# A change to a kernel

A Trainium2 kernel in Tile. Each change is traced through the code before it is run; then its result is given, and at the end why.

## The inputs

From the reference program:

~~~python
D_MODEL = 1024
BATCH = 1
SEQ = 512
DEPTH = 1
GRID_W = 64
NA_HEADS = 8
NA_HEAD_DIM = 64
NA_WIN_H_MAX = 8
NA_WIN_W = 16
NA_WIDTH = NA_HEADS * NA_HEAD_DIM
MLA_HEADS = 8
MLA_Q_RANK = 384
MLA_KV_RANK = 256
MLA_NOPE_DIM = 64
MLA_ROPE_DIM = 32
MLA_V_DIM = 64
MLA_WIDTH = MLA_HEADS * MLA_V_DIM
ROPE_BASE = 10000.0
Q_BLOCK = 128
MIX_WIDTH = NA_WIDTH + MLA_WIDTH
IN_PROJ_WIDTH = 3 * NA_WIDTH + MLA_Q_RANK + MLA_KV_RANK + MLA_ROPE_DIM
PEER_HEADS = 8
PEER_N_KEYS = 128
PEER_N_EXPERTS = PEER_N_KEYS * PEER_N_KEYS
PEER_KEY_DIM = 256
PEER_TOPK = 16
PEER_CHUNK = 128
PLE_DIM = 256
DN_ALPHA = float((2 * DEPTH) ** 0.25)
DN_BETA = float((8 * DEPTH) ** -0.25)
LN_EPS = 1e-5
kernel_name = "hybrid_na_mla_peer_deepnorm_block"
_drawn_inputs = setup_inputs
def setup_inputs(seed: int = 0) -> dict:
    key = jax.random.key(seed)
    ks = jax.random.split(key, 24)
    f32 = jnp.float32
    nrm = lambda k, shape, sc: jax.random.normal(k, shape, f32) * sc
    D = D_MODEL
    qd = MLA_NOPE_DIM + MLA_ROPE_DIM
    return {
        "x": nrm(ks[0], (BATCH, SEQ, D), 1.0),
        "p": nrm(ks[1], (DEPTH, BATCH, SEQ, PLE_DIM), 1.0),
        "emb_ln_g": 1.0 + nrm(ks[2], (D,), 0.02),
        "emb_ln_b": nrm(ks[3], (D,), 0.02),
        "w_in": nrm(ks[4], (DEPTH, D, IN_PROJ_WIDTH), D ** -0.5),
        "mla_q_norm_g": 1.0 + nrm(ks[5], (DEPTH, MLA_Q_RANK), 0.02),
        "mla_kv_norm_g": 1.0 + nrm(ks[6], (DEPTH, MLA_KV_RANK), 0.02),
        "w_uq": nrm(ks[7], (DEPTH, MLA_Q_RANK, MLA_HEADS * qd), MLA_Q_RANK ** -0.5),
        "w_ukv": nrm(ks[8], (DEPTH, MLA_KV_RANK, MLA_HEADS * (MLA_NOPE_DIM + MLA_V_DIM)), MLA_KV_RANK ** -0.5),
        "na_rpb": nrm(ks[9], (DEPTH, NA_HEADS, 2 * NA_WIN_H_MAX - 1, 2 * NA_WIN_W - 1), 0.5),
        "w_o": nrm(ks[10], (DEPTH, MIX_WIDTH, D), MIX_WIDTH ** -0.5 * DN_BETA),
        "ln1_g": 1.0 + nrm(ks[11], (DEPTH, D), 0.02),
        "ln1_b": nrm(ks[12], (DEPTH, D), 0.02),
        "peer_w_q": nrm(ks[13], (DEPTH, D, PEER_HEADS * PEER_KEY_DIM), D ** -0.5),
        "peer_sub_keys": nrm(ks[14], (DEPTH, 2, PEER_N_KEYS, PEER_KEY_DIM // 2), (PEER_KEY_DIM // 2) ** -0.5),
        "peer_u": nrm(ks[15], (DEPTH, PEER_N_EXPERTS, D), D ** -0.5),
        "peer_v": nrm(ks[16], (DEPTH, PEER_N_EXPERTS, D), DN_BETA * PEER_HEADS ** -0.5),
        "ple_w": nrm(ks[17], (DEPTH, PLE_DIM, D), PLE_DIM ** -0.5 * DN_BETA),
        "ple_gate_w": nrm(ks[18], (DEPTH, D, D), D ** -0.5),
        "ple_gate_b": nrm(ks[19], (DEPTH, D), 0.02),
        "ln2_g": 1.0 + nrm(ks[20], (DEPTH, D), 0.02),
        "ln2_b": nrm(ks[21], (DEPTH, D), 0.02),
    }
def setup_inputs(seed=0):
    import zlib
    import numpy as np
    out = dict(_drawn_inputs(seed))
    spreads = {}
    factors = {'mla_q_norm_g': 8.0,
     'mla_kv_norm_g': 8.0,
     'ple_gate_b': 28.182,
     'ln2_g': 8.746,
     'ln2_b': 8.128,
     'na_rpb': 4.672}
    for name, (base, spread) in spreads.items():
        noise = np.random.default_rng([zlib.crc32(name.encode()), seed]).standard_normal(out[name].shape)
        drawn = base * np.exp(spread * noise) if base else spread * noise
        out[name] = __import__('jax').numpy.asarray(drawn.astype(out[name].dtype))
    for name, factor in factors.items():
        out[name] = (out[name] * factor).astype(out[name].dtype)
    return out
~~~

## The kernel

This version passes the check below. Parts that the changes do not touch are left out, as marked.

~~~python
import math
from contextlib import ExitStack
import concourse.bass as bass
import concourse.tile as tile
from concourse import mybir
from concourse._compat import with_exitstack
from concourse.masks import make_identity
F32 = mybir.dt.float32
F32R = mybir.dt.float32r
I32 = mybir.dt.int32
F16 = mybir.dt.float16
U32 = mybir.dt.uint32
AF = mybir.ActivationFunctionType
OP = mybir.AluOpType
AX = mybir.AxisListType
PSUM = bass.MemoryType.PSUM
D = 1024
T = 512
GRID_W = 64
ROWS = 8
HEADS = 8
NK = 128
TOPK = 16
ALPHA = float(2.0 ** 0.25)
EPS = 1e-5
QD = 96
N_G = 128
N_D = T - N_G
# ... lines 29 to 34 stand in the diff
KEPT = 12
KEPT_K = 8
FIRST = 40
PACE = 1.1
AHEAD = 14.0
LAG = 6.0
BESIDE = 26
PRE = BESIDE
OWN = 1.2
OWN_G = 0.7
OWN_G_LATE = 4.0
SEAM = 7.0
WAIT = 8.4
OWN_LATE = 10.0
LATE = 0.57
OT = 8
OV = 5
W_SCALE = 32768.0
G_SPLIT = 1.0
OI_ACT = 2
SPLIT_OH, SPLIT_OJ = 1.0, 0.65
NEG = -1e30
NA_KEYS = 256
NA_FROM = (0, 64, 192, 256)
GATS = 8
NO_GATHER = 1
GE_AHEAD = 3
GES = 8
RAWS = 4
EARLY = 15
LAST_IN = {"gt1": 44, "bs0": 22, "bs1": 27}
LOW = -3.0e38
FEED_NA = 3.1
FEED_LAT = 1.1
GAP_SMALL, GAP_EDGE, GAP_SUMS, GAP_ROUTE = 96, 216, 128, 40
ROW_N = [TOPK // (a + 1) for a in range(TOPK)]
ROW_ST = [sum(ROW_N[:a]) for a in range(TOPK)]
N_CAND = sum(ROW_N)
@with_exitstack
def tile_encoder_layer(ctx: ExitStack, tc: tile.TileContext, A: dict, out: bass.AP):
    nc = tc.nc
    fixed = ctx.enter_context(tc.tile_pool(name="fixed", bufs=1))
    small = ctx.enter_context(tc.tile_pool(name="small", bufs=4))
    small.tile([128, GAP_SMALL], F32, name="gap", bufs=1)
    keep = ctx.enter_context(tc.tile_pool(name="keep", bufs=1))
    psH = ctx.enter_context(tc.tile_pool(name="psH", bufs=2, space=PSUM))
    wst = ctx.enter_context(tc.tile_pool(name="wst", bufs=2))
    dram = ctx.enter_context(tc.tile_pool(name="dram", bufs=1, space=bass.MemoryType.DRAM))
# ... lines 83 to 86 left out
    ple_dram = dram.tile([4, 128, D], F32, name="ple_dram")
# ... lines 88 to 92 left out
    def split(hi, lo, src, scale=None):
        if scale is None:
            cut = nc.scalar.copy(hi, src), nc.vector.tensor_tensor(lo, src, r32(hi), op=OP.subtract)
            for ins, prev in zip(cut, turned):
                tc.add_manual_dep(ins.ins, prev.ins.name, mybir.DependencyInfo(mybir.DependencyClass.NoSync,
                                                                               mybir.DependencyReason.DATA),
                                  reason="order")
            return cut
        else:
            nc.scalar.mul(hi, src, scale)
            nc.vector.scalar_tensor_tensor(lo, src, scale, r32(hi), op0=OP.mult, op1=OP.subtract)
    def stream(src, shape, scale=None):
        raw = wst.tile([128] + shape, F32, name="raw", bufs=3)
        nc.sync.dma_start(raw, src)
        hi = wst.tile([128] + shape, F32R, name="whi")
        lo = wst.tile([128] + shape, F32R, name="wlo")
        cut = split(hi, lo, raw, scale)
        return (hi, lo, cut[0]) if cut else (hi, lo)
# ... lines 111 to 119 left out
    def layer_norm(r, g, b, sums=None, scr=None):
# ... lines 121 to 130 left out
        else:
            neg = mu[:, 1:2]
            nc.vector.tensor_tensor(neg, sums[:, 0:1], sums[:, 1:2], op=OP.add)
            nc.vector.tensor_scalar(neg, neg, -1.0 / D, None, op0=OP.mult)
            sq = wst.tile([128, D], F32, name="raw", bufs=3) if scr is None else scr
            nc.scalar.activation(sq, r, AF.Square, bias=neg, accum_out=ss)
            nc.vector.tensor_scalar(ve, ss, 1.0 / D, EPS, op0=OP.mult, op1=OP.add)
# ... lines 138 to 145 left out
    def row_bcast(pool, src, name, bufs=1):
        t = pool.tile([128, D], F32, name=name, bufs=bufs)
        nc.sync.dma_start(t, bass.AP(tensor=src.tensor, offset=src.offset, ap=[[0, 128], [1, D]]))
        return t
    h = [keep.tile([128, D], F32, name=f"h_{c}") for c in range(4)]
    hTh = keep.tile([128, 2, 8, T // 2], F32R, name="hTh")
    hTl = keep.tile([128, 2, 8, T // 2], F32R, name="hTl")
# ... lines 153 to 156 left out
    def flat_of(t, i, n=1):
        return t.rearrange("p a b c -> p (a b c)")[:, i * T:(i + n) * T]
# ... lines 159 to 176 left out
    def transpose_to(dst_h, dst_l, src, c):
        for g in range(2):
# ... lines 179 to 184 left out
            cut = split(chunk_of(dst_h, ks, c), chunk_of(dst_l, ks, c), v)
        return cut
# ... lines 187 to 201 left out
    def run_heads(kinds, feeds, at_unit):
# ... lines 203 to 205 left out
        def step():
            while feeds:
                if next(feeds[0][1], feeds) is not feeds:
                    return True
                feeds.pop(0)
            return False
        for i in range(-2, len(ids) + 1):
            if i + 2 < len(ids):
                u = ids[i + 2]
                while feeds and feeds[0][0] <= 4 * u[0] + u[1] and step():
# ... lines 216 to 218 left out
            while fed >= 1:
                step()
                fed -= 1
            if 0 <= i < len(ids):
                kd, m, b, hh = ids[i]
                if kd:
                    pts[ids[i]] = transposed([probs.pop(ids[i])], kinds[kd][2])
                elif hh:
                    pts[kd, m, b] = transposed([probs.pop((kd, m, b, x)) for x in range(2)], kinds[kd][2])
            if i >= 2 and i % 2 == 0:
                kd, m, b, _ = ids[i - 1]
                if kd:
                    kinds[kd][1](m, b, [pts.pop((kd, m, b, hh)) for hh in range(2)])
                elif b % 2:
                    kinds[kd][1](m, b, [pts.pop((kd, m, x)) for x in (b - 1, b)])
            if i in at_unit:
                at_unit[i]()
        while step():
# ... lines 237 to 243 left out
    with tc.tile_pool(name="ln0", bufs=1, reuse_waits="tile") as ln0, \
# ... lines 245 to 247 left out
        def value_weight(kk):
            raw = wst.tile([128, 2, 512], F32, name="raw", bufs=3) if kk < 3 else ln0.tile([128, 2, 512], F32,
                                                                                         name="vraw3")
            nc.sync.dma_start(raw, A["w_in"][kk * 256:(kk + 1) * 256, 1024:1536].rearrange("(k p) n -> p k n", p=128))
            vraw.append(raw)
        vraw = []
        rows_in(0)
        wide = {n: ln0.tile([128, D], F32, name=n) for n in ("eg", "eb")}
        eg_row = ln0.tile([1, D], F32, name="egr")
        src = A["emb_ln_g"]
        nc.scalar.dma_start(eg_row, bass.AP(tensor=src.tensor, offset=src.offset, ap=[[0, 1], [1, D]]))
# ... lines 259 to 263 left out
        nc.sync.dma_start(wide["eb"], bass.AP(tensor=src.tensor, offset=src.offset, ap=[[0, 128], [1, D]]))
# ... lines 265 to 300 left out
        def norm_end(c):
            mu, ys = stats.pop(c)
# ... lines 303 to 306 left out
        def turn(c):
            out = []
            for g in range(2):
# ... lines 310 to 314 left out
                out.append((chunk_of(hTh, ks, c), chunk_of(hTl, ks, c), ps.rearrange("p (a b) -> p a b", b=128)))
            return out
        vps = {}
        def values(c, terms, ks, first=False, last=False):
            if c not in vps:
                vps[c] = ps_tile("pj")
            for k in ks:
                for x in terms:
                    nc.tensor.matmul(vps[c], chunk_of(hTl if x == "l" else hTh, k, c), (aTl if x == "w" else aTh)[:, k],
# ... lines 324 to 344 left out
        parts = turn(0)
        ple = ple_first(1)
        norm_begin(1)
        for x in parts:
            split(*x)
# ... lines 350 to 362 left out
        parts = turn(1)
        norm_begin(2)
        for x in parts:
            split(*x)
# ... lines 367 to 371 left out
        parts = turn(2)
        norm_begin(3)
        for x in parts:
            split(*x)
# ... lines 376 to 380 left out
        parts = turn(3)
        values(2, "l", range(8), last=True)
        for x in parts:
            split(*x)
# ... lines 385 to 395 left out
    def proj_steps(ps, w, m=128):
        for k in range(8):
            mm3(ps.rearrange("p (a b) -> p a b", a=2), (w[0][:, k, :m], w[1][:, k, :m]),
                (whole_of(hTh, k), whole_of(hTl, k)), k == 0, k == 7)
# ... lines 400 to 412 left out
    srcs.append(part_src(A["w_uv"], 0, 512, 2))
    for m in range(4):
        if m % 2 == 0:
            srcs.append(part_src(A["w_qr"], m // 2 * 256, 256, 3))
        srcs += [part_src(A["w_qn"], m * 128, 128, 3), part_src(A["w_uk"], m * 128, 128, 2)]
    ready = []
    def next_weight():
        w = ready.pop() if ready else stream(*srcs.pop(0))
        if srcs:
            ready.append(stream(*srcs.pop(0)))
        return w
    def latent_k(i, lat):
# ... lines 425 to 432 left out
        lat.append((cg, sq))
# ... lines 434 to 447 left out
    def latent_k_norm(lat):
# ... lines 449 to 455 left out
        for i, (cg, _) in enumerate(lat):
            nc.vector.tensor_tensor(cg, cg, bc, op=OP.mult)
            split(ckh[:, i, :], ckl[:, i, :], cg)
        yield
    sq_q = ip.tile([128, T], F32, name="sq_q", bufs=1)
    def latent_q(i):
# ... lines 462 to 464 left out
        split(cqh[:, i], cql[:, i], ps, gq[:, i:i + 1])
# ... lines 466 to 479 left out
    def rope_key():
# ... lines 481 to 488 left out
        split(krh, krl, kt)
# ... lines 490 to 495 left out
    def na_proj(m):
# ... lines 497 to 500 left out
        for hh in range(2):
            rows = slice(64 * hh, 64 * hh + 64)
            split(qh[rows, hh], ql[rows, hh], ps[rows], 0.125)
# ... lines 504 to 508 left out
        split(kh, kl, ps)
# ... lines 510 to 525 left out
    def na_product(m, b, pts):
# ... lines 527 to 536 left out
        if b == 3:
            split(aTh[:, m, :], aTl[:, m, :], na_pv.pop(m))
    kpar, qpar = {}, {}
    def latent_values():
        for par in range(2):
            for b in range(2):
                for j, store in ((0, kpar), (1, qpar)):
                    i = par * 4 + b * 2 + j
                    store[par, b] = (flat_of(hTh, i), flat_of(hTl, i))
# ... lines 546 to 567 left out
    def rope_q(r):
        w = next_weight()
        px, py = ps_tile("pj"), ps_tile("pj")
# ... lines 571 to 574 left out
        nc.vector.tensor_tensor(py, py, sinT, op=OP.mult)
        nc.vector.tensor_tensor(t1, t1, py, op=OP.add)
        split(qrh[r], qrl[r], t1)
# ... lines 578 to 581 left out
    def mla_proj(m):
# ... lines 583 to 595 left out
        for par in range(2):
# ... lines 597 to 602 left out
            for st, ps in ((qpar, psq), (kpar, psk)):
                split(st[par, b][0][rows], st[par, b][1][rows], ps[rows])
# ... lines 605 to 620 left out
    def mla_product(m, c, pts):
# ... lines 622 to 628 left out
        if c == 3:
            split(aTh[:, 4 + m, :], aTl[:, 4 + m, :], mla_pv.pop(m))
    def load_w2():
        for kk in range(4):
            raw = wst.tile([128, 2, 512], F32, name="raw", bufs=3)
            nc.sync.dma_start(raw, A["w_o"][kk * 256:(kk + 1) * 256, 512:1024].rearrange("(k p) n -> p k n", p=128))
            split(late_tiles["w2h"][:, 2 * kk:2 * kk + 2], late_tiles["w2l"][:, 2 * kk:2 * kk + 2], raw)
# ... lines 636 to 675 left out
    praw = wst.tile([128, 2, T], F32, name="raw", bufs=3)
    nc.sync.dma_start(praw, A["pT"].rearrange("(k p) t -> p k t", p=128))
    split(pTh, pTl, praw)
    ple_w = stream(A["ple_w"][:, 512:1024].rearrange("(k p) n -> p k n", p=128), [2, 512], scale=0.5)
    for c in range(4):
# ... lines 681 to 687 left out
        end_of_norm = transpose_to(hTh, hTl, h[c], c)
# ... lines 689 to 698 left out
    NGC, NDC = N_G // 128, N_D // 128
    NTG = N_D // GT
    u_rows, v_rows = A["u_rows"], A["v_rows"]
    ge_dram = dram.tile([SPILL, 128, N_U], F32, name="ge_dram")
    g_dram = dram.tile([NTG, 128, 128 * GT], F32, name="g_dram")
    pB = ctx.enter_context(tc.tile_pool(name="pB", bufs=1, reuse_waits="tile"))
    base = [pB.tile([128, D], F32, name=f"base_{c}") if c < NGC else h[c] for c in range(4)]
# ... lines 706 to 710 left out
    def expert_in(i):
# ... lines 712 to 714 left out
        for k in range(8):
            mm3(ps[:, :N_U], (u[0][:, k], u[1][:, k]), (hTh[:, 1, k, :], hTl[:, 1, k, :]), k == 0, k == 7)
# ... lines 717 to 723 left out
    pK = ctx.enter_context(tc.tile_pool(name="pK", bufs=1, reuse_waits="tile"))
# ... lines 725 to 750 left out
    h_s = rw.tile([128, D], F32, name="h_s")
    gb = rw.tile([128, D], F32, name="gb")
    for k in range(8):
        nc.gpsimd.tensor_tensor(whole[:, k, :], r32(hTh[:, 1, k, :]), r32(hTl[:, 1, k, :]), op=OP.add)
# ... lines 755 to 773 left out
    bs = [ctx.enter_context(tc.tile_pool(name="bs0", bufs=1, side="right", reuse_waits="tile")), bs1]
# ... lines 775 to 794 left out
    for g in range(16):
        if g == 6:
            tc.keep_in_program_order(nc.sync.dma_start(gb, bass.AP(
                tensor=A["gate_b"].tensor, offset=A["gate_b"].offset, ap=[[0, 128], [1, D]])))
            nc.sync.dma_start(h_s, h[NGC])
        if g == 1:
            turned.extend(end_of_norm)
# ... lines 802 to 808 left out
        if g < 2:
            first.append((w, ps))
            if g == 0:
                continue
            for lo in range(2):
                for w, ps in first:
                    for k in range(8):
                        mm3(ps[:, lo * 256:lo * 256 + 256], (w[0][:, k], w[1][:, k]),
                            (hTh[:, lo, k, :], hTl[:, lo, k, :]), k == 0, k == 7)
# ... lines 818 to 820 left out
        for k in range(8):
            mm3(ps.rearrange("p (a b) -> p a b", a=2), (w[0][:, k], w[1][:, k]), (whole_of(hTh, k), whole_of(hTl, k)),
# ... lines 823 to 825 left out
    rg = pR.enter_context(tc.tile_pool(name="rg", bufs=1, reuse_waits="tile"))
    rs = pR.enter_context(tc.tile_pool(name="rs", bufs=1, reuse_waits="tile"))
    def route(c, res):
# ... lines 829 to 835 left out
        while a < 16:
# ... lines 837 to 858 left out
        nc.vector.tensor_tensor(d1[:, 1:16], ix[:, 0, 1:16], ix[:, 0, 0:15], op=OP.subtract)
        wide = [128, 16, 16, 8]
        def by_row(x):
            return x.unsqueeze(2).to_broadcast(wide)
        def by_pick(x):
            return x.unsqueeze(1).to_broadcast(wide)
        def row_sum(m, x, out):
            p = bt.tile(wide, F16, name="oh_j")
            nc.vector.tensor_tensor(p, m, by_row(x), op=OP.mult)
            n = 8
            while n > 1:
                nc.vector.tensor_tensor(p[:, 0:n], p[:, 0:n], p[:, n:2 * n], op=OP.add)
                n //= 2
            nc.vector.tensor_tensor(out, p[:, 0], p[:, 1], op=OP.add)
        gone(3)
        m = bt.tile(wide, F16, name="oh_i")
        nc.vector.tensor_tensor(m, by_pick(at_c), by_row(start_c), op=OP.is_ge)
        yield 2.4
        e1 = rt.tile([128, 128], F32, name="e1" + own)
        gone(4)
        row_sum(m, d1, e1.rearrange("p (h k) -> p k h", k=16))
        yield 2.4
        nc.scalar.activation(gw, gw, AF.Exp)
        first_c = rt.tile([128, 16, 8], F16, name="first_c")
        gone(5)
        row_sum(m, dst_c, first_c)
        yield 2.4
        nc.vector.tensor_tensor(at_c, at_c, first_c, op=OP.subtract)
        gone(6)
        m = bt.tile(wide, F16, name="oh_i")
        nc.vector.tensor_tensor(m, by_pick(at_c), by_row(count_c), op=OP.is_equal)
        gs = rt.tile([128, 16], F32, name="gs")[:, 0:8]
        nc.vector.reduce_sum(gs, g3, axis=AX.X)
        nc.vector.reciprocal(gs, gs)
        nc.vector.tensor_tensor(g3, g3, gs.unsqueeze(2).to_broadcast([128, 8, 16]), op=OP.mult)
        yield 2.0
        e2 = rt.tile([128, 128], F32, name="e2" + own)
        row_sum(m, ix[:, 1], e2.rearrange("p (h k) -> p k h", k=16))
        if c < NGC:
            nc.vector.scalar_tensor_tensor(i_sel[:, c, :], e1, 128.0, e2, op0=OP.mult, op1=OP.add)
        res.extend((e1, e2, gw))
        yield 2.5
# ... lines 901 to 906 stand in the diff
        while due > 0:
            done = next(pe_work, 1e9)
            due -= done
        if due < -1e6:
            due = 0.0
    def build_g_split(c, e1, e2, gw):
        nonlocal due, nst
        ps = ps_tile("tr")
        for i, x in enumerate((e1, e2, gw)):
            nc.tensor.transpose(ps[:, i * 128:(i + 1) * 128], x, ident)
        due -= 0.35
        yield None
        e32 = bt.tile([128, 3, 128], F32, name="eT", bufs=1)
        ne = e32[:, 2]
        eT = e32[:, 0:2].rearrange("p a b -> p (a b)").bitcast(F16).rearrange("p (x g s t) -> p x g s t", x=2, s=2, t=OT)
        keys, wt = eT[:, 0], eT[:, 1]
        pairs = bt.tile([128, 128, 2], F16, name="ne", bufs=1)
        nc.vector.tensor_copy(keys.rearrange("p g s t -> p s g t"),
                              ps[:, 0:256].rearrange("p (s g t) -> p s g t", s=2, t=OT))
        w = ps[:, 256:384].rearrange("p (g t) -> p g t", t=OT)
        nc.scalar.mul(wt[:, :, 0], w, W_SCALE)
        nc.scalar.mul(ne, ps[:, 0:128], -1.0)
        nc.vector.tensor_copy(pairs, iota.unsqueeze(2).to_broadcast([128, 128, 2]))
        nc.vector.scalar_tensor_tensor(wt[:, :, 1], w, W_SCALE, wt[:, :, 0], op0=OP.mult, op1=OP.subtract)
        yield 1.2
        np_ = OT // 2
        def products(q, oh, oj):
            out = []
            for r in range(OT // 4):
                ps = ps_tile("tr")
                for i in range(4):
                    a, b = divmod(4 * r + i, 2)
                    for part in range(2):
                        nc.tensor.matmul(ps[:, i * 128:(i + 1) * 128], oj[:, part, a, :, b], oh[:, a, :, b],
                                         start=(part == 0), stop=(part == 1))
                out.append(ps)
            return out
        def leave(q, sums):
            nonlocal stage, nst
            if q * OT % GT == 0:
                gone(f"bs{nst % 2}")
                stage = bs[nst % 2].tile([128, 128, GT], F32, name="g_st")
                nst += 1
            for r, ps in enumerate(sums):
                x = OT * q % GT + 4 * r
                nc.scalar.mul(stage[:, :, x:x + 4], ps.rearrange("p (t i) -> p i t", t=4), 1.0 / W_SCALE)
            if (q + 1) * OT % GT == 0:
                g = (c - NGC) * (128 // GT) + q * OT // GT
# ... lines 955 to 961 stand in the diff
        for q in range(128 // OT):
            oh = bt.tile(wide, F16, name="oh_i")
            by_v = [128, 2 * np_ - OI_ACT, 128, 2]
            nc.vector.tensor_tensor(oh[:, OI_ACT:], pairs.unsqueeze(1).to_broadcast(by_v),
                                    keys[:, q].rearrange("p s (a b) -> p (s a) b", b=2)[:, OI_ACT:].unsqueeze(2)
                                    .to_broadcast(by_v), op=OP.is_equal)
            for i in range(2 * OI_ACT):
                nc.scalar.activation(oh[:, i // 2, :, i % 2], iota, AF.Abs, bias=ne[:, OT * q + i:OT * q + i + 1])
            nc.scalar.activation(oh[:, 0:OI_ACT], oh[:, 0:OI_ACT], AF.Relu, bias=1.0, scale=-1.0)
            if ahead:
                sums = products(*ahead)
                due -= G_SPLIT
            yield SPLIT_OH
            oj = bt.tile([128, 2, np_, 128, 2], F16, name="oh_j")
            for part in range(2):
                nc.vector.tensor_tensor(oj[:, part], oh[:, np_:],
                                        wt[:, q, part].rearrange("p (a b) -> p a b", b=2).unsqueeze(2)
                                        .to_broadcast([128, np_, 128, 2]), op=OP.mult)
                if part == 0:
                    yield SPLIT_OJ
            if ahead:
                leave(ahead[0], sums)
            ahead = (q, oh, oj)
            yield SPLIT_OJ
        sums = products(*ahead)
        due -= G_SPLIT
        yield 0.3
        leave(ahead[0], sums)
    def build_g(c, e1, e2, gw, first):
        nonlocal due, nst
        ps = ps_tile("tr")
        for i, x in enumerate((e1, e2, gw)):
            nc.tensor.transpose(ps[:, i * 128:(i + 1) * 128], x, ident)
        due -= 0.35
        yield None
        eT = bt.tile([128, 3, 128], F32, name="eT", bufs=1)
        nc.vector.tensor_copy(eT, ps[:, 0:384].rearrange("p (a b) -> p a b", b=128))
        yield 0.6
        ne = bt.tile([128, 128], F32, name="ne", bufs=1)
        nc.scalar.mul(ne, ps[:, 0:128], -1.0)
        def products(q, oi, oj):
            out = []
            for r in range(OT // 4):
                ps = ps_tile("tr")
                for i in range(4):
                    nc.tensor.matmul(ps[:, i * 128:(i + 1) * 128], oj[:, 4 * r + i, :], oi[:, 4 * r + i, :],
                                     start=True, stop=True)
                out.append(ps)
            return out
        def leave(q, sums):
            nonlocal stage, nst
            if q * OT % GT == 0:
                gone(f"bs{nst % 2}")
                stage = bs[nst % 2].tile([128, 128, GT], F32, name="g_st")
                nst += 1
            for r, ps in enumerate(sums):
                x = OT * q % GT + 4 * r
                nc.scalar.copy(stage[:, :, x:x + 4], ps.rearrange("p (t i) -> p i t", t=4))
            if (q + 1) * OT % GT == 0:
                g = (c - NGC) * (128 // GT) + q * OT // GT
                if c == NGC:
                    nc.scalar.copy(first_g[:, g], stage[:, SPILL:SPILL + GB, :])
# ... lines 1024 to 1030 stand in the diff
            t0 = OT * q
            oi = bt.tile([128, OT, 128], F32, name="oh_i")
            nc.vector.tensor_tensor(oi[:, 0:first], iota.unsqueeze(1).to_broadcast([128, first, 128]),
                                    eT[:, 0, t0:t0 + first].unsqueeze(2).to_broadcast([128, first, 128]),
                                    op=OP.is_equal)
            for i in range(first, OT):
                nc.scalar.activation(oi[:, i], iota, AF.Abs, bias=ne[:, t0 + i:t0 + i + 1])
            nc.scalar.activation(oi[:, first:OT], oi[:, first:OT], AF.Relu, bias=1.0, scale=-1.0)
            if ahead:
                sums = products(*ahead)
                due -= 1.8
            yield 0.15 * first
            oj = bt.tile([128, OT, 128], F32, name="oh_j")
            for i in range(OT):
                nc.vector.tensor_scalar(oj[:, i], iota, eT[:, 1, t0 + i:t0 + i + 1], eT[:, 2, t0 + i:t0 + i + 1],
                                        op0=OP.is_equal, op1=OP.mult)
                if i == OT // 2 - 1:
                    yield 0.257 * OT / 2
            if ahead:
                leave(ahead[0], sums)
            ahead = (q, oi, oj)
            yield 0.257 * OT / 2
        sums = products(*ahead)
        due -= 1.8
        yield 0.3
        leave(ahead[0], sums)
    def rows(ix, x, dots, ks):
        for k in ks:
            u = (rg if k % 5 == 2 else wst).tile([128, D], F32, name=("whi", "wlo", "row", "whi", "wlo")[k % 5], bufs=1 if k % 5 == 2 else 2)
            nc.gpsimd.indirect_dma_start(out=u[:], out_offset=None, in_=u_rows,
                                         in_offset=bass.IndirectOffsetOnAxis(ap=ix[:, k:k + 1], axis=0))
            nc.vector.tensor_tensor_reduce(u, u, x, op0=OP.mult, op1=OP.add, accum_out=dots[:, k:k + 1], scale=1.0,
                                           scalar=0.0)
            yield 1.17
    def own_rows(e1, e2, gw):
        ix = rs.tile([128, 128], I32, name="s_ix")
        nc.vector.scalar_tensor_tensor(ix, e1, 128.0, e2, op0=OP.mult, op1=OP.add)
        dots = rs.tile([128, 128], F32, name="s_dot")
        yield 0.4
        yield from rows(ix, h_s, dots, range(128))
        nc.scalar.activation(dots, dots, AF.Gelu)
# ... lines 1072 to 1080 stand in the diff
            if k in (BESIDE - 12, BESIDE - 5):
                n = len(raw)
# ... lines 1083 to 1094 stand in the diff
    gating = False
    loaded = rings = 0
    def load_u():
        nonlocal loaded, rings
        i = loaded
        if i in early:
            raw = early[i]
            if i in home_of:
                last_in[home_of[i][0]] = i
        else:
            name = next((n for n in idle if idle[n] and i <= LAST_IN[n]), None)
            if name:
                raw = idle[name].pop(0)
                home_of[i] = name, raw
                last_in[name] = i
            else:
                if sum(r[0] not in home_of and r[0] not in early for r in raws) == RAWS:
                    return False
                if rings % RAWS == RAWS - 1:
                    raw = rg.tile([128, 8, 128], F32, name="raw_u")
                else:
                    raw = wst.tile([128, 8, 128], F32, name="raw", bufs=3)
                rings += 1
            ins = nc.sync.dma_start(raw, A["uT"][i])
            if i == EARLY:
                tc.keep_in_program_order(ins)
        raws.append((i, raw))
        loaded += 1
        return True
    def fill():
        while loaded < LEAD and load_u():
            pass
    kept = []
    def leave_u(i, ps):
        k = i - SPILL
        if 0 <= k < KEPT_K:
            if k % 2 == 0:
                name = ("g_raw", "g_raw", "g_hi", "g_lo")[k // 2]
                kept.append(pK.tile([128, 2, N_U], F32, name=name, bufs=2 if k < 4 else 1))
            ge = kept[k // 2][:, k % 2]
        else:
            ge = pB.tile([128, N_U], F32, name="ge", bufs=GES)
# ... lines 1137 to 1142 left out
    def lead_block():
# ... lines 1144 to 1147 left out
        i, raw = raws.pop(0)
        ps = psH.tile([128, 512], F32, name="hp") if gating else ps_tile("mm", 4)
        for k in range(8):
            nc.tensor.matmul(ps[:, :N_U], raw[:, k], whole[:, k, :], start=(k == 0), stop=(k == 7))
            if k == 3 and last:
                leave_u(*last.pop())
            if k % 2 and tasks:
                tasks.pop(0)()
            yield PRODUCT_U
        last.append((i, ps))
        u_done = i + 1
        if i in home_of:
            name, t = home_of[i]
            idle[name].append(t)
# ... lines 1162 to 1169 left out
    def gate_raw(j):
        raw = pK.tile([128, 512], F32, name="g_raw", bufs=2)
        k = j % 8
        nc.sync.dma_start(raw, A["gate_w"][k * 128:(k + 1) * 128, j // 8 * 512:(j // 8 + 1) * 512])
        return raw
    def gate_cut(raw):
        hi = pK.tile([128, 512], F32R, name="g_hi")
        lo = pK.tile([128, 512], F32R, name="g_lo")
        return (hi, lo), [lambda: nc.scalar.copy(hi, raw),
                          on_vector(0.6, lambda: nc.vector.tensor_tensor(lo, raw, r32(hi), op=OP.subtract))]
    def gate_end(gps, hs):
# ... lines 1181 to 1194 left out
        for c in range(7):
            if c < 4:
                tasks.append(on_vector(0.6, lambda c=c: begin(c)))
            if 1 <= c < 5:
                tasks.append(lambda c=c: middle(c - 1))
            if c >= 3:
                tasks.append(on_vector(1.2, lambda c=c: end(c - 3)))
    def gate_and_leads():
        nonlocal gating
        for n in range(FIRST):
            if n == FIRST - 4:
                graw = [gate_raw(0), gate_raw(1)]
                gating = True
            if n == FIRST - 2:
                w, cut = gate_cut(graw.pop(0))
                tasks.extend([cut[0], nothing, cut[1]])
            yield from lead_block()
        for j in range(16):
            if j % 8 == 0:
                while tasks:
                    tasks.pop(0)()
                gps = [ps_tile("mm", 4) for _ in range(4)]
            k = j % 8
            for c in range(4):
                mm3(gps[c], (chunk_of(hTh, k, c), chunk_of(hTl, k, c)), w, k == 0, k == 7)
                yield PRODUCT_G
            if j + 1 < 16:
                w, cut = gate_cut(graw.pop(0))
                if j + 2 < 16:
                    graw.append(gate_raw(j + 2))
                tasks[0:0] = [cut[0], nothing, cut[1]]
            if k == 7:
                gate_end(gps, slice(j // 8 * 512, j // 8 * 512 + 512))
                yield from lead_block()
                yield from lead_block()
            yield from lead_block()
        while tasks:
            yield from lead_block()
        gating = False
        while True:
            n = len(raws)
            yield from lead_block()
            if not n and not raws:
                break
        while tasks:
            tasks.pop(0)()
        if last:
            leave_u(*last.pop())
    pe_work = gate_and_leads()
    own, own_due = None, 0.0
# ... lines 1245 to 1250 stand in the diff
                continue
            run_pe(amount)
            own_due += amount * share
            while own and own_due > 0:
                x = next(own, None)
                if x is None or not x:
                    own_due = -1e9
                    break
                run_pe(x)
                own_due -= x
    with tc.manual_schedule(engines={nc.vector.engine, nc.scalar.engine, nc.tensor.engine, nc.sync.engine,
                                     nc.gpsimd.engine}):
        fill()
        held = []
        run(route(NGC, held))
        own = own_rows(*held)
        run_pe(next(own))
        own_due = -OWN_LATE
        for c in range(NGC + 1, 4):
            res = []
            if c > NGC + 1:
                run(route(0, []), OWN)
            run(route(c, res), OWN)
            if c > NGC + 1:
                run_pe(WAIT)
            run(build_g_split(c, *res), OWN)
        own_due = 1e9
        run([0.0], 1.0)
        side = beside()
        run_pe(next(side))
        for _ in own:
# ... lines 1282 to 1287 stand in the diff
        build = build_g(NGC, *held, OV)
        next(build)
        run_pe(next(side))
        own = side
        own_due = -OWN_G_LATE
# ... lines 1293 to 1298 stand in the diff
        i = order[n]
        if opens:
            if n // GB % 2 == 0:
                t = pX.tile([128, NTG, GB, GT], F32, name="gt1")
            else:
                t = pV.tile([128, NTG, GB, GT], F32, name="gt0")
        g = slice(q * NTG // 4 + (q == 1), (q + 1) * NTG // 4 - (q == 0))
        if q < 2:
            nc.scalar.copy(t[:, N_S // GT - 2 + q], g_last[q][:, i:i + GB, :])
        nc.sync.dma_start(t[:, g].rearrange("p g i t -> p g (i t)"),
                          g_dram[g, :, i * GT:(i + GB) * GT].rearrange("g p x -> p g x"))
        return t
    def block_of_u(n):
        i = n - KEPT + LEAD
        return i if LEAD <= i < 128 else None
    def in_wst(n):
        return n % 2 and KEPT + 128 - LEAD < n < 124
    def load_v(n):
        raw = wst.tile([128, D], F32, name="raw", bufs=3) if in_wst(n) else pV.tile([128, D], F32, name="v_raw", bufs=3)
        nc.sync.dma_start(raw, v_rows[order[n] * 128:(order[n] + 1) * 128, :])
        return raw
    with tc.manual_schedule(engines={nc.vector.engine, nc.scalar.engine, nc.tensor.engine, nc.sync.engine,
                                     nc.gpsimd.engine}):
        gating = True
        for _ in pe_work:
            pass
    pR.close()
# ... lines 1326 to 1332 stand in the diff
    n_gat = 0
    def gat():
        nonlocal n_gat
        name, n = (("gat", GATS - 4), ("gat_w", 2), ("gat_v", 2))[max(0, n_gat % GATS // 2 - 1)]
        n_gat += 1
        return pG.tile([128, D], F32, name=name, bufs=n)
    for name, n in (("gat_w", 2), ("gat", GATS - 4), ("gat_v", 2)):
        pG.tile([128, D], F32, name=name, bufs=n)
    def fetch_u(c, k):
        u = gat()
        nc.gpsimd.indirect_dma_start(out=u[:], out_offset=None, in_=u_rows,
                                     in_offset=bass.IndirectOffsetOnAxis(ap=i_sel[:, c, k:k + 1], axis=0))
        return u
    def gather_u(c, k, u=None):
        u = fetch_u(c, k) if u is None else u
        nc.vector.tensor_tensor_reduce(u, u, h[c], op0=OP.mult, op1=OP.add, accum_out=hdot[:, c, k:k + 1],
                                       scale=1.0, scalar=0.0)
    def gather_act(c):
        nc.scalar.activation(hdot[:, c, :], hdot[:, c, :], AF.Gelu)
        nc.vector.tensor_tensor(hdot[:, c, :], hdot[:, c, :], g_sel[:, c, :], op=OP.mult)
    def gather_v(c, k):
        u = gat()
        nc.gpsimd.indirect_dma_start(out=u[:], out_offset=None, in_=v_rows,
                                     in_offset=bass.IndirectOffsetOnAxis(ap=i_sel[:, c, k:k + 1], axis=0))
        nc.vector.scalar_tensor_tensor(base[c], u, hdot[:, c, k:k + 1], base[c], op0=OP.mult, op1=OP.add)
    def gather_steps():
        for c in range(NGC):
            for k in range(128):
                yield lambda c=c, k=k: gather_u(c, k)
            yield lambda c=c: gather_act(c)
            for k in range(128):
                yield lambda c=c, k=k: gather_v(c, k)
    def expert_out(x, c, halves=(0, 1)):
        n, ah, al, vh, vl = x
        cs = slice(c * 128, (c + 1) * 128)
        for i, (a, b) in enumerate(((ah, vh), (ah, vl), (al, vh))):
            for hf in halves:
                nc.tensor.matmul(acc[c][hf], a[:, cs], b[:, hf * 512:(hf + 1) * 512],
                                 start=(n == 0 and i == 0), stop=(n == 127 and i == 2))
    steps = list(gather_steps())
    late = []
    with tc.manual_schedule(engines={nc.vector.engine, nc.scalar.engine, nc.tensor.engine, nc.sync.engine,
                                     nc.gpsimd.engine}):
# ... lines 1376 to 1381 stand in the diff
                gt = gt_next
            if n < 128 - GB:
                for q in range(4):
                    if n % GB == (GB // 2 - 1 + q if n < KEPT + 128 - LEAD + 4 else GB - 2 + q // 2):
                        gt_next = load_g(n // GB * GB + GB, 3 - q if n < GB else q, gt_next, q == 0)
            if n not in v_cut:
                raw = v_next.pop(n, None) or load_v(n)
            if n in v_cut:
                vh, vl = v_cut[n]
                ah = pO.tile([128, N_D], F32R, name="a_hi")
                al = pO.tile([128, N_D], F32R, name="a_lo")
            elif n in (124, 125):
                vh = wst.tile([128, D], F32R, name="whi")
                vl = wst.tile([128, D], F32R, name="wlo")
# ... lines 1396 to 1402 stand in the diff
                    vh, vl = v_homes[n_home % 2]
                    n_home += 1
                ah = pO.tile([128, N_D], F32R, name="a_hi")
                al = pO.tile([128, N_D], F32R, name="a_lo")
            if 0 <= n + GE_AHEAD - (128 - SPILL) < SPILL:
                ge = pB.tile([128, N_U], F32, name="ge", bufs=GES)
                nc.sync.dma_start(ge, ge_dram[order[n + GE_AHEAD]])
                ge_t[order[n + GE_AHEAD]] = ge
            ge = ge_t.pop(i)
            a = gt[:, :, n % GB, :]
            dn = gt[:, N_S // GT:, n % GB, :]
            nc.vector.tensor_tensor(dn, dn, ge.rearrange("p (g t) -> p g t", t=GT), op=OP.mult)
# ... lines 1415 to 1424 stand in the diff
            u = block_of_u(n)
            if u:
                expert_in(u)
            if n >= NO_GATHER:
                spent += 1 if u else LATE
            upto = min(len(steps), PRE + math.ceil((len(steps) - PRE) * spent / (128 - (1 - LATE) * LEAD - 3 - NO_GATHER)))
            for f in steps[done:upto]:
                f()
            done = upto
        for c in range(NDC):
            for hf in range(2):
                for x in late:
                    expert_out(x, c, (hf,))
    turned.clear()
    lg = row_bcast(pG, A["ln2_g"], "gat", GATS - 4)
    lb = row_bcast(pG, A["ln2_b"], "gat", GATS - 4)
    for c in range(4):
        fsum = None
        if c >= NGC:
            fsum = small.tile([128, 2], F32, name="fsum", bufs=2)
            for hf in range(2):
                hs = slice(hf * 512, (hf + 1) * 512)
                nc.vector.scalar_tensor_tensor(base[c][:, hs], base[c][:, hs], 1.0, acc[c - NGC][hf], op0=OP.mult,
                                               op1=OP.add, accum_out=fsum[:, hf:hf + 1])
        layer_norm(base[c], lg, lb, fsum, pG.tile([128, D], F32, name="gat_w", bufs=2))
        nc.sync.dma_start(out[c * 128:(c + 1) * 128, :], base[c])
def _layout(inputs):
    import numpy as np
    I = {k: np.asarray(v) for k, v in inputs.items()}
    perm = np.arange(T).reshape(ROWS, GRID_W).T.reshape(-1)
    A = {}
    A["x"] = I["x"][0][perm]
    A["pT"] = I["p"][0, 0][perm].T
    for n in ("emb_ln_g", "emb_ln_b"):
        A[n] = I[n]
    for n in ("ln1_g", "ln1_b", "ln2_g", "ln2_b"):
        A[n] = I[n][0]
    A["gate_b"] = I["ple_gate_b"][0]
    w_in = I["w_in"][0]
    A["w_in"] = w_in
    A["qg"] = I["mla_q_norm_g"][0].reshape(3, 128).T
    A["kg"] = I["mla_kv_norm_g"][0].reshape(2, 128).T
# ... lines 1467 to 1509 left out
def kernel(**inputs):
# ... lines 1511 to 1519 left out
    out = nc.dram_tensor("out_0_dram", (T, D), F32, kind="ExternalOutput").ap()
# ... lines 1521 to 1524 left out
    res = np.empty((1, T, D), got.dtype)
    res[0, perm] = got
    return res
~~~

## The check

Each version is built for the chip and then run in the instruction-level simulator with its race detector on. The run must end, and the outputs must be finite and agree with the reference within bounds. A version can fail by a data race, a semaphore race, a deadlock, NaN or inf, wrong values, a read of memory that it has not written, or a refusal by the build. The simulator fills memory that was never written with NaN and refuses most reads of bytes that still belong to an earlier tile. Tile gives a tile its slot at its first write; tiles of one tag take their slots in the order in which the code first writes them, while other ready work may be reordered; a deadlock over slots is found when the kernel is built.

## Change 1, to the kernel above

~~~diff
--- before.py
+++ after.py
@@ -29,6 +29,7 @@
 N_S = 128
 N_U = N_D - N_S
 GT = 32
+G_PARTS = 4
 GB = 8
 LEAD = 104
 SPILL = 88
@@ -901,6 +902,13 @@
     due = AHEAD
     nst = 0
     g_last = []
+    parts = []
+    def send():
+        if parts:
+            g, t, x = parts.pop(0)
+            n = 128 // G_PARTS
+            nc.scalar.dma_start(g_dram[g][:, x * n * GT:(x + 1) * n * GT],
+                                t[:, x * n:(x + 1) * n].rearrange("p i t -> p (i t)"))
     def run_pe(amount):
         nonlocal due
         due += amount * PACE
@@ -955,7 +963,7 @@
                 if c == NGC and g >= N_S // GT - 2:
                     g_last.append(stage)
                 else:
-                    nc.scalar.dma_start(g_dram[g], stage.rearrange("p i t -> p (i t)"))
+                    parts.extend((g, stage, x) for x in range(G_PARTS))
         stage = None
         ahead = None
         wide = [128, 2 * np_, 128, 2]
@@ -1024,7 +1032,7 @@
                 if c == NGC and g >= N_S // GT - 2:
                     g_last.append(stage)
                 else:
-                    nc.scalar.dma_start(g_dram[g], stage.rearrange("p i t -> p (i t)"))
+                    parts.extend((g, stage, x) for x in range(G_PARTS))
         stage = None
         ahead = None
         for q in range(128 // OT):
@@ -1072,9 +1080,13 @@
         yield 0.0
         nc.vector.tensor_tensor(gw, gw, dots, op=OP.mult)
     v_cut = {}
+    v_homes = [[flat_of(t, 2 * x, 2) for t in (hTh, hTl)] for x in range(2)]
     def beside():
         nonlocal due
         raw = []
+        def cut(n):
+            split(*v_homes[n], raw[n])
+            v_cut[n] = v_homes[n]
         for k, x in enumerate(rows(i_sel[:, 0, :], h[0], hdot[:, 0, :], range(BESIDE))):
             if k == BESIDE - 12:
                 due -= SEAM
@@ -1083,12 +1095,11 @@
                 raw.append(rw.tile([128, D], F32, name="h_s" if n else "gb"))
                 nc.sync.dma_start(raw[n], v_rows[(SPILL + n) * 128:(SPILL + n + 1) * 128, :])
             yield x
-        for n in range(2):
-            hi = wst.tile([128, D], F32R, name="whi")
-            lo = wst.tile([128, D], F32R, name="wlo")
-            split(hi, lo, raw[n])
-            v_cut[n] = hi, lo
-            yield 1.2
+            if k == BESIDE - 4:
+                cut(0)
+                yield 1.2
+        cut(1)
+        yield 1.2
     PRODUCT_U, PRODUCT_G = 0.49 * N_U / 288, 0.69
     raws = []
     tasks = []
@@ -1245,6 +1256,7 @@
     def run(steps, share=0.0, n=2):
         nonlocal own_due
         for amount in steps:
+            send()
             if amount is None:
                 for _ in range(n if own else 0):
                     run_pe(next(own, 0.0))
@@ -1282,6 +1294,8 @@
             pass
         own = None
         run_pe(LAG)
+        while parts:
+            send()
         first_g = pX.tile([128, NTG, GB, GT], F32, name="gt1")
         nc.sync.dma_start(first_g[:, 128 // GT:].rearrange("p g i t -> p g (i t)"),
                           g_dram[128 // GT:, :, SPILL * GT:(SPILL + GB) * GT].rearrange("g p x -> p g x"))
@@ -1293,6 +1307,8 @@
         run(build, OWN_G)
         for x in own:
             run_pe(x)
+        while parts:
+            send()
         pb.close()
     order = list(range(SPILL, 128)) + list(range(SPILL))
     def load_g(n, q, t, opens):
@@ -1326,7 +1342,6 @@
     pV = ctx.enter_context(tc.tile_pool(name="pV", bufs=1, side="right", reuse_waits="tile"))
     pG = ctx.enter_context(tc.tile_pool(name="pG", bufs=1, reuse_waits="tile"))
     pO = ctx.enter_context(tc.tile_pool(name="pO", bufs=2, side="right", reuse_waits="tile"))
-    v_homes = [[flat_of(t, 2 * x, 2) for t in (hTh, hTl)] for x in range(2)]
     n_home = 0
     psA = ctx.enter_context(tc.tile_pool(name="psA", bufs=1, space=PSUM, reuse_waits="tile"))
     acc = [[psA.tile([128, 512], F32, name=f"acc{c}{hf}") for hf in range(2)] for c in range(NDC)]
@@ -1376,6 +1391,7 @@
         gt_next = first_g
         v_next = {n: load_v(n) for n in (2, 3, 4)}
     done, spent = PRE, 0
+    held_a = []
     with tc.manual_schedule(engines={nc.vector.engine, nc.sync.engine}):
         for n, i in enumerate(order):
             if n % GB == 0:
@@ -1396,7 +1412,7 @@
                 a2 = wst.tile([128, 2, N_D], F32R, name="raw", bufs=3)
                 ah, al = a2[:, 0], a2[:, 1]
             else:
-                if in_wst(n):
+                if in_wst(n) or n in (2, 3):
                     vh = wst.tile([128, D], F32R, name="whi")
                     vl = wst.tile([128, D], F32R, name="wlo")
                 else:
@@ -1415,10 +1431,23 @@
             if n not in v_cut:
                 split(vh, vl, raw)
             turned.clear()
-            cut = split(ah.rearrange("p (g t) -> p g t", t=GT), al.rearrange("p (g t) -> p g t", t=GT), a)
+            late.append((n, ah, al, vh, vl))
+            parts = [t.rearrange("p (g t) -> p g t", t=GT) for t in (ah, al)] + [a]
+            if n in v_cut:
+                held_a.append([t[:, :N_S // GT] for t in parts])
+                parts = [t[:, N_S // GT:] for t in parts]
+            cut = split(*parts)
             turned.append(cut[0])
-            late.append((n, ah, al, vh, vl))
-            if n < 124:
+            if n in v_cut:
+                for c in range(1, NDC):
+                    expert_out(late[n], c)
+                if n == 1:
+                    for x in held_a:
+                        split(*x)
+                    for x in late:
+                        expert_out(x, 0)
+                    late = []
+            elif n < 124:
                 for c in range(NDC):
                     expert_out(late[0], c)
                 late = []
~~~

### Trace

1. The hunks in the diff's order.
- `G_PARTS = 4`: a new constant.
- `parts`, `send()`: a list in the outer function, and a scalar-queue DMA of a quarter of a `g_st` tile into `g_dram[g]`.
- `leave` in both builders: `parts.extend(...)` replaces one DMA.
- `v_homes` moves up. `beside` now cuts value blocks 0 and 1 into `hTh`/`hTl` instead of `whi`/`wlo`.
- `run` calls `send()` per step. Two `while parts` drains are added.
- Final loop: `held_a` is added. n = 2, 3 take `whi`/`wlo`. For n = 0, 1 the split of `a` is divided at group 4, and `expert_out` for c = 0 is delayed until n = 1.

2. Shapes of `send`. n = 128 // 4 = 32, GT = 32. The destination columns are x*1024 to (x+1)*1024 with x = 0..3, which cover 4096 = 128*GT. The source `t[:, 32x:32x+32]` is contiguous and flattens to 1024. Both sides are [128, 1024] F32, and the scalar queue may issue a plain SBUF-to-DRAM DMA. Every byte of the old transfer is sent once.

3. Is a `g_st` slot rewritten before its four quarters are issued? In `build_g_split` a stage covers GT/OT = 4 values of q. Each q yields three times, and `run` sends once per yield, so 12 sends occur per stage against 4 entries. `bs[nst % 2]` returns to one pool after two stages, about 24 sends. Stage 0 fills at `leave(3)` inside trip q = 4 and is emptied within four steps; stage 2 opens at `leave(8)` in trip 9.
At the end of c = 2, `leave(15)` adds four entries after the last yield. The following `run(route(0, []), OWN)` has at least the five printed yields, and the next c = 3 stage goes to the other pool. This closes.

4. Are all quarters out before the reads? After c = 3 four entries remain. `run([0.0], 1.0)` sends one, then `while parts: send()` sends three, ahead of the `first_g` DMA that reads groups 4..11. That read takes columns 2816..3071, which lie in quarter x = 2. The DRAM tile is tracked, so the read waits for the writes' completion.
In `build_g`, groups 0 and 1 are queued while 2 and 3 go to `g_last`. Stages 8 to 11 alternate pools; the g = 2 stage in bs0 opens in trip 9, long after g = 0's quarters left in trips 4 and 5. The second drain precedes `pb.close()` and every `load_g`.

5. Is the name `parts` misused? The earlier `parts = turn(3)` is followed by `parts = []` before any `send`. The final loop rebinds it to a list of three views, but every `run`, `send` and builder has finished by then. It closes.

6. The riskiest move: `flat_of(t, 2x, 2)` gives columns 0..1023 and 1024..2047 of 4096, that is `hTh[:, 0, 0:4]` and `hTh[:, 0, 4:8]`. The gate matmuls read `chunk_of(hTh, k, c)` for all four chunks, hence this half too. If `cut(0)` stood before them in program order, the gate would read value rows. How far is `pe_work` by then?
PRODUCT_U = 0.49*256/288 = 0.436, so a lead block costs 3.48. FIRST = 40 blocks cost 139.4. The gate's last matmul (j = 15) comes after 15*(2.76 + 3.48) + 2*3.48 + 2.76 = 103.4 more, about 243 in all.

7. Supply to `run_pe` before `beside`: AHEAD 14. Steps: four routes at no less than the printed 2.4*3 + 2.0 + 2.5 = 11.7 each give 46.8. Two split builds of 1.2 + 16*2.3 + 0.3 = 38.3 give 76.6. WAIT adds 8.4. The own rows add 128*1.17 + 0.4 = 150.2, and all of these are run, since `own_due = 1e9` would drain any that are left through `run_pe`. The sum is 282, times PACE 1.1 is 310. With 14 it is 324. Subtracting 32 for `G_SPLIT` and 0.7 for the transposes leaves about 291, already above 243.

8. By `cut(0)` more has been added: LAG*1.1 = 6.6, 22 rows and more (28), less SEAM 7. `build_g` supplies about 42*1.1 = 46, less at most 15 products at 1.8 = 27. The position is about 338 of 104*3.48 + 44 = 406. The body of `on_vector` and the start of `lead_block` are left out; the margin of 95 exceeds the dozens of 0.6 to 1.2 costs shown, and omitted route yields only enlarge it. So the gate matmuls precede the cut in program order and a tracked write-after-read wait orders the bytes. `cut(1)` comes later still.

9. Other readers of that half afterwards: `expert_in` reads `hTh[:, 1, k, :]`; lead blocks read `whole`, made from half 1. The router projections (g loop) came earlier. None conflicts.

10. Are `raw[0]` and `raw[1]` there at the cuts? BESIDE - 12 = 14 and BESIDE - 5 = 21 append `gb` and `h_s`; `cut(0)` runs after k = 22, `cut(1)` after k = 25. The dot products of the own rows that read `h_s` have all been issued before. `for x in own: run_pe(x)` exhausts the generator, so `v_cut` holds 0 and 1.

11. Homes in the last loop. n = 0, 1 occupy `v_homes[0]`, `v_homes[1]`; n = 2, 3 now use two `whi`/`wlo` slots, which the gathered rows release after their reductions. n = 4 takes `v_homes[0]` after n = 1's matmuls were issued. Parity stays alternating, and 126 and 127 get different homes. The `expert_in` stream lines are partly left out, but `block_of_u` is None until n = 12, and by then n = 2, 3 have been consumed in program order. No circular wait shows.

12. The divided split. The views are [128, 12, 32]; `[:, :4]` is columns 0..127 (c = 0), `[:, 4:]` columns 128..383 (c = 1, 2). n = 0: the upper part is split, then `expert_out(late[0], 1)` and 2. n = 1: `late[1]` is its own entry, the two held parts are split, and c = 0 runs for n = 0 then n = 1; `late = []`. n = 2 uses `late[0]` as itself. Each column of `ah` and `al` is written before its matmul. The held source is groups 0..3 of `first_g`, copied by `build_g`, and `dn` multiplies only groups 4 up, so the delay alters no value.

13. Does holding starve a slot? `a_hi` and `a_lo` have two buffers: n = 0 and 1 take both, and both are freed by matmuls issued at n = 1, before n = 2 asks. The Vector order (products, lower parts, held parts) waits on nothing from n = 2.

14. PSUM: six separate `acc` banks. For c = 0 the first matmul is still n = 0, i = 0 with `start`; n = 1 accumulates. The Trainium skill's PSUM page says such a first matmul clears bits over its own bank and quadrants only, so the delayed c = 0 group cannot disturb c = 1, 2.

15. `turned`: the held splits get a NoSync edge from n = 1's scalar copy to later copies on the same engine, a forward edge. No cycle.

16. Space: no tag grows; two `whi`/`wlo` pairs are freed in `beside` and taken again at n = 2, 3.

17. Nothing found stands as a fault. The riskiest access is the early write of `hTh[:, 0]` in `cut(0)`; it is closed by the routes, the split builds and the own rows stepped beside them, which carry `pe_work` past the last gate matmul. What remains open is the omitted stream and lead lines. The forecast is a pass.

Verdict before the run: it passes the check (chance of passing: 87 in 100).

### Result

The version passed the check. It also gave the right result on a Trainium2 chip.

## Why change 1 passed

A near version produced NaN or inf:

~~~text
NonfiniteError: g_dram_3024 has 32768 nan elements, 12.5%
~~~

From that version to this one:

~~~diff
--- before.py
+++ after.py
@@ -1295,4 +1295,6 @@
         own = None
         run_pe(LAG)
+        while parts:
+            send()
         first_g = pX.tile([128, NTG, GB, GT], F32, name="gt1")
         nc.sync.dma_start(first_g[:, 128 // GT:].rearrange("p g i t -> p g (i t)"),
~~~

The change could most easily break where `g_dram` is first read back. `leave` now only queues four quarters per stage, and a quarter leaves only when `send()` is called. The last `leave` of `build_g_split(3, ...)` comes after that generator's last yield, so group 11 is queued with no `run` step behind it. `run([0.0], 1.0)` makes one `send()`, for x = 0. The code that follows up to `first_g` steps `own` and `side` and calls `run_pe`, none of which sends.

The `first_g` DMA reads groups 4 to 11, columns 88*32 = 2816 to 3071, which lie in quarter x = 2 (columns 2048 to 3071). In the near version x = 1, 2 and 3 of group 11 are still in `parts` at that read. The message fits exactly: the read covers 8*128*256 = 262144 elements, and group 11's share is 128*256 = 32768, or 12.5%.

`while parts: send()` before `first_g` issues all three in program order ahead of the read, so the tracked dependency on `g_dram` can make the read wait for them. The rule comes from the code and the message: the tracked dependency can make a read wait only for a write ahead of it in program order, and the simulator fills unwritten memory with NaN.

The trace in hindsight. The forecast was right. Step 4 decided it: one quarter goes in `run([0.0], 1.0)`, three in the drain, and columns 2816..3071 lie in quarter x = 2. The near version's 32768 elements confirm that count. Step 17 named the early write of `hTh[:, 0]` as the riskiest access, while the run shows how narrowly the drain carries the case; step 4 had closed it all the same. Steps 7 and 8 recount to about 291 and 338 against 243, but they rest partly on left-out lines of `lead_block` and `on_vector`; the pass settles that doubt for this version, and the correct chip result agrees. The divided split and delayed c = 0 products of steps 12 to 14 are settled too.

To carry over. When one DMA is cut into queued pieces sent by later steps, count the pieces still queued at the first read of the destination and check that a drain stands before that read.
